# A change to a kernel

A Trainium2 kernel in Tile. Each change is traced through the code before it is run; then its result is given, and at the end why.

## The inputs

From the reference program:

~~~python
D_MODEL = 2048
BATCH = 1
SEQ = 256
DEPTH = 2
ATT_HEAD_DIM = 64
ATT_SLOTS = 8
DILATION_PAIRS = ((128, 1), (512, 4), (2048, 16))
N_DIL = len(DILATION_PAIRS)
ATT_HEADS = ATT_SLOTS * N_DIL
ATT_WIDTH = ATT_HEADS * ATT_HEAD_DIM
ATT_OUT = ATT_SLOTS * ATT_HEAD_DIM
SSD_HEAD_DIM = 64
SSD_INNER = D_MODEL // 2
SSD_HEADS = SSD_INNER // SSD_HEAD_DIM
SSD_GROUPS = 2
SSD_HPG = SSD_HEADS // SSD_GROUPS
SSD_STATE = 128
SSD_CONV = 5
SSD_CHUNK = 128
CONV_CH = SSD_INNER + 2 * SSD_GROUPS * SSD_STATE
POOL_WINDOWS = (2, 4, 8, 16)
POOL_GROUP = D_MODEL // 16
POOL_WIDTH = POOL_GROUP * len(POOL_WINDOWS)
MIX_WIDTH = ATT_OUT + SSD_INNER + POOL_WIDTH
IN_SIZES = (ATT_WIDTH, ATT_WIDTH, ATT_WIDTH, SSD_INNER, CONV_CH, 2 * SSD_HEADS, POOL_WIDTH)
IN_WIDTH = sum(IN_SIZES)
D_FF = -(-8 * D_MODEL // (3 * 256)) * 256
RMS_EPS = 1e-6
NEG_INF = -1e30
kernel_name = "hybrid_dilated_ssd_pool_encoder"
_drawn_inputs = setup_inputs
def setup_inputs(seed: int = 0) -> dict:
    key = jax.random.key(seed)
    ks = jax.random.split(key, 20)
    f32 = jnp.float32
    nrm = lambda k, shape, scale: jax.random.normal(k, shape, f32) * scale
    dt0 = jnp.exp(jax.random.uniform(ks[6], (DEPTH, 2, SSD_HEADS), f32) * (math.log(0.1) - math.log(0.001))
                  + math.log(0.001))
    return {
        "x": nrm(ks[0], (BATCH, SEQ, D_MODEL), 1.0),
        "norm1_w": 1.0 + nrm(ks[1], (DEPTH, D_MODEL), 0.02),
        "w_in": nrm(ks[2], (DEPTH, D_MODEL, IN_WIDTH), D_MODEL ** -0.5),
        "conv_w": nrm(ks[3], (DEPTH, SSD_CONV, CONV_CH), SSD_CONV ** -0.5),
        "conv_b": nrm(ks[4], (DEPTH, CONV_CH), 0.02),
        "dt_bias": dt0 + jnp.log(-jnp.expm1(-dt0)),
        "a_log": jnp.log(jax.random.uniform(ks[7], (DEPTH, 2, SSD_HEADS), f32, 1.0, 16.0)),
        "d_skip": 1.0 + nrm(ks[8], (DEPTH, SSD_HEADS), 0.02),
        "ssd_norm_w": 1.0 + nrm(ks[9], (DEPTH, SSD_INNER), 0.02),
        "pool_w": nrm(ks[10], (DEPTH, len(POOL_WINDOWS), POOL_GROUP, POOL_GROUP), POOL_GROUP ** -0.5),
        "pool_scale": 1.0 + nrm(ks[11], (DEPTH, POOL_WIDTH), 0.02),
        "w_out": nrm(ks[12], (DEPTH, MIX_WIDTH, D_MODEL), MIX_WIDTH ** -0.5),
        "norm2_w": 1.0 + nrm(ks[13], (DEPTH, D_MODEL), 0.02),
        "w_gate": nrm(ks[14], (DEPTH, D_MODEL, D_FF), D_MODEL ** -0.5),
        "w_up": nrm(ks[15], (DEPTH, D_MODEL, D_FF), D_MODEL ** -0.5),
        "w_down": nrm(ks[16], (DEPTH, D_FF, D_MODEL), D_FF ** -0.5),
        "final_norm_w": 1.0 + nrm(ks[17], (D_MODEL,), 0.02),
    }
def setup_inputs(seed=0):
    import zlib
    import numpy as np
    out = dict(_drawn_inputs(seed))
    spreads = {}
    factors = {'d_skip': 6.145,
     'ssd_norm_w': 3.456,
     'pool_scale': 5.417,
     'norm2_w': 3.356,
     'final_norm_w': 2.826}
    for name, (base, spread) in spreads.items():
        noise = np.random.default_rng([zlib.crc32(name.encode()), seed]).standard_normal(out[name].shape)
        drawn = base * np.exp(spread * noise) if base else spread * noise
        out[name] = __import__('jax').numpy.asarray(drawn.astype(out[name].dtype))
    for name, factor in factors.items():
        out[name] = (out[name] * factor).astype(out[name].dtype)
    return out
~~~

## The kernel

This version passes the check below. Parts that the changes do not touch are left out, as marked.

~~~python
from contextlib import ExitStack
import numpy as np
import concourse.bass as bass
import concourse.tile as tile
from concourse import mybir
F32 = mybir.dt.float32
F32R = mybir.dt.float32r
AF = mybir.ActivationFunctionType
ALU = mybir.AluOpType
L = 2
T = 256
KT = 16
D = 2048
DFF = 5632
PARTS = (4, 4, 3)
ATT = 1536
INNER = 1024
EPS = 1e-6
SLOT_D = [2.0 ** (-(s + 1) / 3.0) for s in range(8)]
GROUP_C = [2.0 ** (-8.0 * g / 3.0) for g in range(3)]
P_N1, P_N2, P_CW, P_CB, P_SN, P_PS, P_DT, P_NUM = 0, 16, 32, 92, 104, 112, 116, 118
C_U, C_ONE, C_LW, C_ID, C_QS, C_NUM = 0, 128, 256, 384, 512, 516
LEAD = 3
RAW_AHEAD = 2
HELD = 2
HEADS_AT = 6
CONV_ORDER = (8, 9, 10, 11, 0, 1, 2, 3, 4, 5, 6, 7)
MIX_ATT = (8, 9, 10, 14)
MIX_POOL = (15, 13, 12, 11)
def trunk(ctx, tc, xT, xin, wall, par, fin, dsk, plw, cst, dtab, rcnt, out):
    nc = tc.nc
    PE, ACT, DVE, POOL = nc.tensor, nc.scalar, nc.vector, nc.gpsimd
    const = ctx.enter_context(tc.tile_pool(name="const", bufs=1))
    xres = ctx.enter_context(tc.tile_pool(name="xres", bufs=2))
    rawp = ctx.enter_context(tc.tile_pool(name="rawp", bufs=3))
    hlp = ctx.enter_context(tc.tile_pool(name="hlp", bufs=LEAD + 2))
    s2 = ctx.enter_context(tc.tile_pool(name="s2", bufs=38))
    s1 = ctx.enter_context(tc.tile_pool(name="s1", bufs=10))
    pp = ctx.enter_context(tc.tile_pool(name="pp", bufs=4))
    ep = ctx.enter_context(tc.tile_pool(name="ep", bufs=8))
    sm = ctx.enter_context(tc.tile_pool(name="sm", bufs=2))
    accp = ctx.enter_context(tc.tile_pool(name="accp", bufs=4, space=bass.MemoryType.PSUM))
    auxp = ctx.enter_context(tc.tile_pool(name="auxp", bufs=4, space=bass.MemoryType.PSUM))
    drp = ctx.enter_context(tc.tile_pool(name="drp", bufs=2, space=bass.MemoryType.DRAM))
    ctx.enter_context(tc.manual_schedule())
    def t2(name, dt=F32):
        return s2.tile([128, 512], dt, tag="t2", name=name)
    def t1(name, dt=F32):
        return s1.tile([128, 256], dt, tag="t1", name=name)
    def t3(name, dt=F32):
        return ep.tile([128, 3, T], dt, tag="e", name=name)
    def bank(name):
        return auxp.tile([128, 512], F32, tag="aux", name=name)
    units = []
    off = 0
    def add(kind, l, j, n=KT, **kw):
        nonlocal off
        w = n * 128
        units.append(dict(kind=kind, l=l, j=j, n=n, w=w, src=wall[off:off + 128 * w].rearrange("(p w) -> p w", p=128), **kw))
        off += 128 * w
    def build_units():
        for l in range(L):
# ... lines 63 to 78 left out
            for n in range(HELD, 4):
                for q in range(4):
                    add("out", l, n, q=q, nq=4)
            f0 = 0
            for p, nf in enumerate(PARTS):
                for f in range(f0, f0 + nf):
                    for kind in ("gate", "up"):
                        for q in range(4):
                            add(kind, l, f, q=q, nq=4)
                for n in range(4):
                    for q in range(nf):
                        add("down", l, n, q=q, nq=nf, part=p, f0=f0)
                f0 += nf
    build_units()
    NU = len(units)
    raw = {}
    halves = {}
    def load(i):
        if i < NU:
            u = units[i]
            raw[i] = rawp.tile([128, 2048], F32, tag="raw", name="raw")[:, :u["w"]]
            if i == 0:
                for c in range(0, 2048, 512):
                    nc.sync.dma_start(raw[i][:, c:c + 512], u["src"][:, c:c + 512])
            else:
                nc.sync.dma_start(raw[i], u["src"])
    def prep(hx):
        i, h = divmod(hx, 2)
        if i >= NU:
            return
        n = units[i]["n"]
        s = slice(0, (n + 1) // 2 * 128) if h == 0 else slice((n + 1) // 2 * 128, n * 128)
        w = s.stop - s.start
        hi = hlp.tile([128, 1024], F32R, tag="hi", name="whi")[:, :w]
        lo = hlp.tile([128, 1024], F32R, tag="lo", name="wlo")[:, :w]
        q = 512 if i == 0 else 1024
        for c in range(0, w, q):
            e = min(c + q, w)
            r = raw[i][:, s.start + c:s.start + e]
            ACT.copy(hi[:, c:e], r)
            DVE.tensor_tensor(lo[:, c:e], r, hi[:, c:e].bitcast(F32), op=ALU.subtract)
        halves[hx] = (hi, lo)
    xs = [xres.tile([128, D], F32, tag="xs", name="xs") for _ in range(2)]
    xt = {}
    def x_load(k):
        for kk in range(k, k + 4, 2):
            t = t2("xt")
            nc.sync.dma_start(t.rearrange("p (a b) -> p a b", a=2), xT[:, kk:kk + 2])
            xt[kk], xt[kk + 1] = t[:, :T], t[:, T:]
    epst = const.tile([128, 1], F32, name="epst")
    DVE.memset(epst, EPS)
    warm = const.tile([128, 1], F32, name="warm")
    ACT.activation(warm, epst, AF.Square)
    pr = const.tile([128, L, P_NUM], F32, name="pr")
    nc.sync.dma_start(pr, par)
    for i in range(RAW_AHEAD):
        x_load(4 * i)
        load(i)
    cs = const.tile([128, C_NUM], F32, name="cs")
    ds = const.tile([128, L, 16], F32, name="ds")
    dtb = const.tile([128, 2, 512], F32, name="dtb")
    def const_load(n):
        if n == 0:
            nc.sync.dma_start(cs, cst)
        elif n == 12:
            for c in range(2):
                nc.sync.dma_start(xs[c], xin[c])
        elif n == 4:
            nc.gpsimd.dma_start(ds, dsk.partition_broadcast(128))
            nc.sync.dma_start(dtb, dtab)
    triU = cs[:, C_U:C_U + 128]
    triL = cs[:, C_LW:C_LW + 128]
    ones = cs[:, C_ONE:C_ONE + 128]
    ident = cs[:, C_ID:C_ID + 128]
    st = {}
    def xpair(k, l, off, v=None):
        if k == 0:
            st["xp"] = [None] * KT
        t = t2("xp", F32R)
        v = xt[k] if v is None else v
        w = pr[:, l, off + k:off + k + 1]
        ACT.activation(t[:, :T], v, AF.Copy, scale=w)
        DVE.scalar_tensor_tensor(t[:, T:], v, w, t[:, :T].bitcast(F32), op0=ALU.mult, op1=ALU.subtract)
        st["xp"][k] = t
    def residual(n, accs):
        for c in range(2):
            x = xs[c][:, n * 512:n * 512 + 512]
            DVE.tensor_tensor(x, x, accs[c], op=ALU.add)
    def squares(n):
        if n == 0:
            st["ssq"] = sm.tile([128, 8], F32, name="ssq", bufs=1)
        for c in range(2):
            q = t2("sq")
            ACT.activation(q, xs[c][:, n * 512:n * 512 + 512], AF.Square, accum_out=st["ssq"][:, c * 4 + n:c * 4 + n + 1])
    def xtrans_feat(n, l, off, half):
        p = bank("xf")
        for b in range(2):
            f = (4 * n + 2 * half + b) * 128
            for c in range(2):
                PE.transpose(p[:, b * T + c * 128:b * T + c * 128 + 128], xs[c][:, f:f + 128], ident)
                yield
        for b in range(2):
            xpair(4 * n + 2 * half + b, l, off, p[:, b * T:b * T + T])
    def rstd_cols():
        r = sm.tile([128, T + 4], F32, name="rbc", bufs=1)
        q = r[:, T:T + 2]
        DVE.tensor_reduce(q, st["ssq"].rearrange("p (c n) -> p c n", c=2), axis=mybir.AxisListType.X, op=ALU.add)
        ACT.activation(q, q, AF.Sqrt, scale=1.0 / D, bias=epst)
        DVE.reciprocal(q, q)
        st["r"] = r
    def rstd_rows():
        r = st["r"]
        p = bank("rr")
        for c in range(2):
            PE.matmul(p[:, c * 128:c * 128 + 128], lhsT=r[:, T + c:T + c + 1].to_broadcast([128, 128]), rhs=ident,
                      start=True, stop=True)
            yield
        ACT.copy(r[:, :T], p[:, :T])
    def rstd_parity():
        r = st["r"]
        p = bank("rp")
        for c in range(2):
            PE.matmul(p[:, c:c + 1], lhsT=r[:, c:T:2], rhs=ident[:, :1], start=True, stop=True)
            yield
        DVE.tensor_copy(r[:, T + 2:T + 4], p[:, :2])
    def sqacc(k):
        if k == 0:
            st["sa"] = t1("sa")
            ACT.activation(st["sa"], xt[0], AF.Square)
        else:
            q = t1("sq")
            ACT.activation(q, xt[k], AF.Square)
            (DVE if k == KT - 1 else POOL).tensor_tensor(st["sa"], st["sa"], q, op=ALU.add)
    def stats_pe():
        p = bank("ss")
        sa = st["sa"]
        PE.matmul(p[:, :T], lhsT=ones, rhs=sa, start=True, stop=True)
        for c in range(2):
            PE.matmul(p[:, T + c:T + c + 1], lhsT=sa[:, c * 128:(c + 1) * 128], rhs=ones[:, :1],
                      start=True, stop=True)
            PE.matmul(p[:, T + 2 + c:T + 3 + c], lhsT=sa[:, c::2], rhs=ones[:, :1], start=True, stop=True)
        r = sm.tile([128, T + 4], F32, name="rbc", bufs=1)
        ACT.activation(r, p[:, :T + 4], AF.Sqrt, scale=1.0 / D, bias=epst)
        DVE.reciprocal(r, r)
        st["r"] = r
    def comb(acc, name="cd"):
        c = t1("cc")
        ACT.copy(c, acc[:, T:])
        d = t1(name)
        DVE.tensor_tensor(d, acc[:, :T], c, op=ALU.add)
        return d
    def weights(i, k):
        nh = (units[i]["n"] + 1) // 2
        hi, lo = halves[2 * i + k // nh]
        c = slice((k % nh) * 128, (k % nh) * 128 + 128)
        return hi[:, c], lo[:, c]
    def mm_tile(acc, w, rhs, first, last):
        hi, lo = w
        if not last:
            PE.matmul(acc, lhsT=hi, rhs=rhs, start=first, stop=False)
            side_slot()
        PE.matmul(acc[:, T:], lhsT=lo, rhs=rhs[:, :T], start=False, stop=False)
        side_slot()
        if last:
            PE.matmul(acc, lhsT=hi, rhs=rhs, start=False, stop=True)
    def mm_feature(i, operand, n, mid):
        acc = accp.tile([128, 512], F32, tag="acc", name="acc")
        for k in range(n):
            mid(k)
            mm_tile(acc, weights(i, k), operand(k), k == 0, k == n - 1)
        del halves[2 * i], halves[2 * i + 1]
        return acc
    def mm_token(i, operand, parity, mid):
# ... lines 252 to 254 left out
        if q == 0:
            st["tacc", key] = [accp.tile([128, 512], F32, tag="acc", name="acc") for _ in range(2)]
# ... lines 257 to 278 left out
    def at(step, fn, *a, pos=6):
        sched.setdefault(step, []).append((pos, fn, a))
    active = []
    def run_side(step, k):
        todo = [t for t in sched.get(step, []) if t[0] == k]
        if todo:
            sched[step] = [t for t in sched[step] if t[0] != k]
            if not sched[step]:
                del sched[step]
        for _, fn, a in todo:
            g = fn(*a)
            if g is not None:
                active.append(g)
    def side_slot():
        if active:
            try:
                next(active[0])
            except StopIteration:
                active.pop(0)
                side_slot()
    def side_flush():
        while active:
            side_slot()
    def dt_evac(l, acc):
        S = st["ssd"]
# ... lines 304 to 313 left out
        S.update(xv=x, w=w, u=u, ln=ln, ev=e, da=da)
    def dt_exp(l):
        S = st["ssd"]
        w = S["w"]
        ACT.activation(w[:32], w[:32], AF.Exp)
        ea = sm.tile([128, 1], F32, name="ea")
        ACT.activation(ea[:32], pr[:32, l, P_DT + 1:P_DT + 2], AF.Exp)
        S["ea"] = ea
    def dt_ln():
        S = st["ssd"]
        u, ln = S["u"], S["ln"]
        DVE.tensor_scalar(u[:32], S["w"][:32], 1.0, None, op0=ALU.add)
        ACT.activation(ln[:32], u[:32], AF.Ln)
    def dt_fin():
        S = st["ssd"]
        x, w, u, ea, ln, e, da = (S.pop(n) for n in ("xv", "w", "u", "ea", "ln", "ev", "da"))
        DVE.tensor_scalar(e[:32], u[:32], -1.0, None, op0=ALU.add)
        DVE.tensor_tensor(e[:32], w[:32], e[:32], op=ALU.subtract)
        DVE.reciprocal(u[:32], u[:32])
        DVE.tensor_tensor(e[:32], e[:32], u[:32], op=ALU.mult)
        DVE.tensor_tensor(e[:32], e[:32], ln[:32], op=ALU.add)
        dt = w
        DVE.scalar_tensor_tensor(dt[:32], x[:32], 0.0, e[:32], op0=ALU.max, op1=ALU.add)
        DVE.tensor_scalar(da[:32], dt[:32], ea[:32], -1.0, op0=ALU.mult, op1=ALU.mult)
        S["dt"], S["da"] = dt, da
    def dt_cols():
        S = st["ssd"]
        p = bank("dtp")
        for n, src in enumerate((S["dt"], S["da"])):
            for c in range(2):
                o = (2 * n + c) * 32
                PE.transpose(p[:, o:o + 32], src[:32, c * 128:(c + 1) * 128], ident[:32, :32])
                yield
        dc = sm.tile([128, 4, 32], F32, name="dcol")
        DVE.tensor_copy(dc, p[:, :128].rearrange("p (a b) -> p a b", a=4))
        S["dcol"] = dc
        del S["dt"], S["da"]
    def cumsums():
        S = st["ssd"]
# ... lines 353 to 371 left out
        ac = sm.tile([128, 2, 32], F32, name="acol")
        DVE.tensor_copy(ac, p[:, :64].rearrange("p (a b) -> p a b", a=2))
        nb = sm.tile([128, 32], F32, name="nbias")
# ... lines 375 to 378 left out
        dr = drp.tile([16, 512], F32, name="rowd")
        nc.gpsimd.dma_start(dr, rows[:16])
        S.update(ac=ac, nb=nb, dr=dr)
    def conv(l, j, acc):
        S = st["ssd"]
        d = comb(acc)
        pad = pp.tile([128, 272], F32, tag="pad", name="pad")
        POOL.memset(pad[:, 0:2], 0.0)
        POOL.memset(pad[:, T + 2:T + 4], 0.0)
        POOL.tensor_tensor(pad[:, 2:T + 2], d, st["r"][:, :T], op=ALU.mult)
        S["pad", j] = pad
    def conv_tap0(l, j):
        S = st["ssd"]
        a = t1("cv")
        w = P_CW + 5 * j
        ACT.activation(a, S["pad", j][:, 0:T], AF.Copy, scale=pr[:, l, w:w + 1])
        S["cv", j] = a
    def conv_taps(l, j):
        S = st["ssd"]
        pad, a = S.pop(("pad", j)), S["cv", j]
        w = P_CW + 5 * j
        for m in range(1, 5):
            DVE.scalar_tensor_tensor(a, pad[:, m:m + T], pr[:, l, w + m:w + m + 1], a, op0=ALU.mult, op1=ALU.add)
    def conv_silu(l, j):
        S = st["ssd"]
        if j < 8:
            o = t1("xf")
            S["xf", j] = o
        else:
            g = (j - 8) % 2
            if j < 10:
                S["bc", g] = t2("bc")
            o = S["bc", g][:, (j - 8) // 2 * T:(j - 8) // 2 * T + T]
        ACT.activation(o, S.pop(("cv", j)), AF.Silu, bias=pr[:, l, P_CB + j:P_CB + j + 1])
    def cb(g):
        S = st["ssd"]
# ... lines 415 to 426 left out
    def xtrans(j):
        S = st["ssd"]
        xf = S.pop(("xf", j))
# ... lines 430 to 440 left out
    def row_load(h):
        S = st["ssd"]
        t = t2("rowb")
        nc.gpsimd.dma_start(t, S["dr"][h].partition_broadcast(128))
        S["row", h] = t
    def decay(h):
        S = st["ssd"]
        row = S.pop(("row", h))
        e = t3("e").rearrange("p a (c b) -> p (a c) b", c=2)
        ac = S["ac"]
        f, b = h, 16 + h
        POOL.tensor_scalar(e[:, 0], row[:, 0:128], ac[:, 0, f:f + 1], 0.0, op0=ALU.subtract, op1=ALU.min)
        POOL.tensor_scalar(e[:, 2], row[:, 128:256], ac[:, 1, f:f + 1], 0.0, op0=ALU.subtract, op1=ALU.min)
        POOL.tensor_scalar(e[:, 3], row[:, 256:384], ac[:, 0, b:b + 1], 0.0, op0=ALU.subtract, op1=ALU.min)
        POOL.tensor_scalar(e[:, 5], row[:, 384:512], ac[:, 1, b:b + 1], 0.0, op0=ALU.subtract, op1=ALU.min)
        S["e", h] = (e, row)
    def decay_exp(h):
        S = st["ssd"]
        e, row = S["e", h]
        nb = S["nb"]
        f, b = h, 16 + h
        ACT.activation(e[:, 1], row[:, 128:256], AF.Exp, bias=nb[:, f:f + 1])
        ACT.activation(e[:, 4], row[:, 256:384], AF.Exp, bias=nb[:, b:b + 1])
        for o in (0, 3):
            v = e[:, o:o + 3:2]
            ACT.activation(v, v, AF.Exp)
        S["e", h] = e
    def gmat(h):
        S = st["ssd"]
# ... lines 470 to 473 left out
        def stt(o, s, msk):
            DVE.scalar_tensor_tensor(o, o, s, msk, op0=ALU.mult, op1=ALU.mult)
# ... lines 476 to 481 left out
    def ymm(h):
        S = st["ssd"]
# ... lines 484 to 495 left out
    def z_evac(g, accs):
        S = st["ssd"]
        for c in range(2):
            z = t2("zs")
            ACT.activation(z, accs[c], AF.Silu, scale=st["r"][:, T + c:T + c + 1])
            S["z", c, g] = z
    def gate_skip(l, g):
        S = st["ssd"]
        for c in range(2):
            x = S["x", c, g].rearrange("p (h e) -> p h e", h=8)
            POOL.tensor_tensor(x, x, ds[:, l, g * 8:g * 8 + 8].to_broadcast([128, 8, 64]), op=ALU.mult)
    def gate_mul(g):
        S = st["ssd"]
        ss = S["ss", g] = sm.tile([128, 2], F32, name="yss")
        for c in range(2):
            x, z = S.pop(("x", c, g)), S["z", c, g]
            DVE.tensor_tensor(x, S["y", g][c], x, op=ALU.add)
            DVE.tensor_tensor(z, z, x, op=ALU.mult)
            ACT.activation(x, z, AF.Square, accum_out=ss[:, c:c + 1])
        S.pop(("y", g))
    def gate_norm(g):
        S = st["ssd"]
        q = sm.tile([128, 2], F32, name="ysq")
        ACT.activation(q, S.pop(("ss", g)), AF.Sqrt, scale=1.0 / 512, bias=epst)
        rr = sm.tile([128, 2], F32, name="yr")
        DVE.reciprocal(rr, q)
        for c in range(2):
            z = S["z", c, g]
            DVE.tensor_scalar(z, z, rr[:, c:c + 1], None, op0=ALU.mult)
    def gate2(l, g, half):
        S = st["ssd"]
        p = bank("yt")
        for b in range(2):
            o = (2 * half + b) * 128
            for c in range(2):
                PE.transpose(p[:, b * T + c * 128:b * T + c * 128 + 128], S["z", c, g][:, o:o + 128], ident)
                yield
        for b in range(2):
            kt = g * 4 + 2 * half + b
            t = t2("mix", F32R)
            w = pr[:, l, P_SN + kt:P_SN + kt + 1]
            v = p[:, b * T:(b + 1) * T]
            ACT.activation(t[:, :T], v, AF.Copy, scale=w)
            DVE.scalar_tensor_tensor(t[:, T:], v, w, t[:, :T].bitcast(F32), op0=ALU.mult, op1=ALU.subtract)
            st["mix"][kt] = t
        if half == 1:
            for c in range(2):
                del S["z", c, g]
    def v_evac(g, accs):
        for c in range(2):
            t = t2("v")
            col = T + c if g == 0 else T + 2 + c
            ACT.activation(t, accs[c], AF.Copy, scale=st["r"][:, col:col + 1])
            st["v", g, c] = t
    def qk_evac(pair, m, acc):
        if m % 3 == 0:
            st["qk", pair, m // 3] = t3("qk")
        d = comb(acc)
        o = st["qk", pair, m // 3][:, m % 3]
        if m < 3:
            DVE.scalar_tensor_tensor(o, d, cs[:, C_QS + pair:C_QS + pair + 1], st["r"][:, :T],
                                     op0=ALU.mult, op1=ALU.mult)
        else:
            DVE.tensor_tensor(o, d, st["r"][:, :T], op=ALU.mult)
    def att_a(pair, c):
        q, k = st["qk", pair, 0], st["qk", pair, 1]
        p = [bank("sc") for _ in range(2)]
        for o, n, m in ((0, T, 0), (T, 128, 1), (T + 128, 128, 2)):
            for sl in range(2):
                a = slice(64 * sl, 64 * sl + 64)
                PE.matmul(p[sl][:, o:o + n], lhsT=q[a, m, c::2], rhs=k[a, m] if m == 0 else k[a, m, c::2],
                          start=True, stop=True)
        if c == 1:
            del st["qk", pair, 0], st["qk", pair, 1]
        for sl in range(2):
            s = t2("s")
            mx = sm.tile([128, 4], F32, tag="mx", name="mx", bufs=6)
            DVE.tensor_tensor_reduce(s, p[sl], dtb[:, c], scale=SLOT_D[2 * pair + sl], scalar=-3e38, op0=ALU.add,
                                     op1=ALU.max, accum_out=mx[:, 0:1])
            DVE.tensor_scalar(mx[:, 1:2], mx[:, 0:1], -1.0, None, op0=ALU.mult)
            ACT.activation(s, s, AF.Exp, bias=mx[:, 1:2], accum_out=mx[:, 2:3])
            st["p", pair, sl, c] = (s, mx)
    def att_n(pair, c):
        for sl in range(2):
            s, mx = st["p", pair, sl, c]
            DVE.reciprocal(mx[:, 3:4], mx[:, 2:3])
            DVE.tensor_scalar(s, s, mx[:, 3:4], None, op0=ALU.mult)
            st["p", pair, sl, c] = s
    def att_b(pair, sl, c):
        s = st["p", pair, sl, c]
        p = bank("pt")
        for b in range(4):
            PE.transpose(p[:, b * 128:b * 128 + 128], s[:, b * 128:b * 128 + 128], ident)
            yield
        t = t2("pts")
        ACT.copy(t, p)
        st["p", pair, sl, c] = t
    def att_c(pair, c):
        if c == 0:
            st["op", pair] = bank("op")
        p = st["op", pair]
        pt = [st.pop(("p", pair, sl, c)) for sl in range(2)]
        vs = (st["v", 0, 0], st["v", 0, 1], st["v", 1, c], st["v", 2, c])
        for b in range(4):
            for sl in range(2):
                h = (2 * pair + sl) * 64
                PE.matmul(p[64 * sl:64 * sl + 64, c * 128:c * 128 + 128], lhsT=vs[b][:, h:h + 64],
                          rhs=pt[sl][:, b * 128:b * 128 + 128], start=(b == 0), stop=(b == 3))
        del pt
        if c == 0:
            return
        del st["op", pair]
        t = t2("mix", F32R)
        pv = p[:, :T].rearrange("p (c j) -> p j c", c=2)
        hv = t[:, :T].rearrange("p (j c) -> p j c", c=2)
        lv = t[:, T:].rearrange("p (j c) -> p j c", c=2)
        ACT.copy(hv, pv)
        DVE.tensor_tensor(lv, pv, hv.bitcast(F32), op=ALU.subtract)
        st["mix"][MIX_ATT[pair]] = t
        if pair == 3:
            for g in range(3):
                for c in range(2):
                    del st["v", g, c]
    def pool_load(l):
        t = t2("plw")
        nc.gpsimd.dma_start(t, plw[l])
        st["plw"] = t
        st["rc"] = [t2("rc") for _ in range(2)]
        for n in range(2):
            nc.gpsimd.dma_start(st["rc"][n], rcnt[n].partition_broadcast(128))
    def pool_evac(g, acc):
        d = comb(acc)
        up = pp.tile([128, 272], F32, tag="pad", name="pad")
        POOL.memset(up[:, 0:8], 0.0)
        POOL.memset(up[:, T + 8:T + 16], 0.0)
        DVE.tensor_tensor(up[:, 8:T + 8], d, st["r"][:, :T], op=ALU.mult)
        a = up
        lo, hi = 0, 272
        for m in range(g + 1):
            b = pp.tile([128, 272], F32, tag="pad2", name="pad2", bufs=2)
            sh = (1, 0) if m == 0 else (1 << (m - 1), 1 << (m - 1))
            lo, hi = lo + sh[0], hi - sh[1]
            POOL.tensor_tensor(b[:, lo:hi], a[:, lo - sh[0]:hi - sh[0]], a[:, lo + sh[1]:hi + sh[1]], op=ALU.add)
            a = b
        m = t1("pm")
        POOL.tensor_tensor(m, a[:, 8:T + 8], st["rc"][g // 2][:, (g % 2) * T:(g % 2) * T + T], op=ALU.mult)
        POOL.tensor_tensor(m, m, up[:, 8:T + 8], op=ALU.subtract)
        st["pm", g] = m
    def pool_mm(l, g):
        m = st.pop(("pm", g))
        p = bank("pl")
        PE.matmul(p[:, :T], lhsT=st["plw"][:, g * 128:g * 128 + 128], rhs=m, start=True, stop=True)
        yield
        t = t2("mix", F32R)
        w = pr[:, l, P_PS + g:P_PS + g + 1]
        ACT.activation(t[:, :T], p[:, :T], AF.Copy, scale=w)
        DVE.scalar_tensor_tensor(t[:, T:], p[:, :T], w, t[:, :T].bitcast(F32), op0=ALU.mult, op1=ALU.subtract)
        st["mix"][MIX_POOL[g]] = t
        if g == 0:
            del st["plw"], st["rc"]
    def ff_up(f, accs):
        st["fv"] = []
        for c in range(2):
            v = t2("fv")
            DVE.scalar_tensor_tensor(v, accs[c], st["r"][:, T + c:T + c + 1], st["sg"][c], op0=ALU.mult, op1=ALU.mult)
            st["fv"].append(v)
        del st["sg"]
    def ff_trans(f, half, fv):
        p = bank("ft")
        for b in range(2):
            o = (2 * half + b) * 128
            for c in range(2):
                PE.transpose(p[:, b * T + c * 128:b * T + c * 128 + 128], fv[c][:, o:o + 128], ident)
                yield
        for b in range(2):
            t = t2("ffp", F32R)
            v = p[:, b * T:b * T + T]
            ACT.copy(t[:, :T], v)
            DVE.tensor_tensor(t[:, T:], v, t[:, :T].bitcast(F32), op=ALU.subtract)
            st["ff", 4 * f + 2 * half + b] = t
    def fin_load():
        st["fw"] = [t2("fw") for _ in range(4)]
        for n in range(4):
            nc.gpsimd.dma_start(st["fw"][n], fin[n * 512:n * 512 + 512].partition_broadcast(128))
    def fin_weight(n):
        for c in range(2):
            x = xs[c][:, n * 512:n * 512 + 512]
            POOL.tensor_tensor(x, x, st["fw"][n], op=ALU.mult)
    def final():
        q = sm.tile([128, 2], F32, name="fsq")
        DVE.tensor_reduce(q, st["ssq"].rearrange("p (c n) -> p c n", c=2), axis=mybir.AxisListType.X, op=ALU.add)
        ACT.activation(q, q, AF.Sqrt, scale=1.0 / D, bias=epst)
        r = sm.tile([128, 2], F32, name="fr")
        DVE.reciprocal(r, q)
        for c in range(2):
            x = xs[c][:, 1536:]
            DVE.scalar_tensor_tensor(x, x, r[:, c:c + 1], st["fw"][3], op0=ALU.mult, op1=ALU.mult)
            (nc.sync if c == 0 else nc.scalar).dma_start(out[c][:, 1536:], x)
        for c, a, b, on_act in ((0, 0, 512, True), (1, 0, 512, False), (0, 512, 1024, True), (1, 512, 1536, False),
                                (0, 1024, 1536, True)):
            x = xs[c][:, a:b]
            if on_act:
                ACT.activation(x, x, AF.Copy, scale=r[:, c:c + 1])
            else:
                DVE.tensor_scalar(x, x, r[:, c:c + 1], None, op0=ALU.mult)
            nc.sync.dma_start(out[c][:, a:b], x)
    def evac(i, acc):
        u = units[i]
        kind, l, j = u["kind"], u["l"], u["j"]
        if kind == "dt":
# ... lines 706 to 710 left out
            at(i + 7, cumsums)
            st["mix"] = [None] * 16
        elif kind == "xbc":
            conv(l, j, acc)
# ... lines 715 to 722 left out
            if j == HEADS_AT:
                b = i + 2
                for h in range(16):
                    at(b + h - (0 if h == 0 else 1), row_load, h, pos="a")
                    at(b + h + 1, decay, h, pos="a")
                    at(b + h + 1, decay_exp, h, pos="b")
# ... lines 729 to 737 left out
        elif kind == "z":
            if j == 3:
                st["ssd"] = {}
            if j % 4 == 3:
                if i == 3:
                    at(i + 2, z_evac, 0, acc, pos="c")
                else:
                    z_evac(j // 4, acc)
        elif kind == "v":
            if j % 4 == 3:
                v_evac(j // 4, acc)
        elif kind == "qk":
            pair, m = divmod(j, 6)
            qk_evac(pair, m, acc)
            if m == 5:
                b = i + 3 if pair == 0 else i + 2
                for c in range(2):
                    at(b + c, att_a, pair, c, pos=13)
                    at(b + c + 1, att_n, pair, c, pos="a")
                    for sl in range(2):
                        at(b + c + 1, att_b, pair, sl, c, pos=5)
                    at(b + c + 2, att_c, pair, c, pos=2)
        elif kind == "u":
            if j == 3:
                pass
            pool_evac(j, acc)
            at(i + 2, pool_mm, l, j, pos=11)
        elif kind == "out":
            residual(j, acc)
            squares(j)
            at(i + 2, xtrans_feat, j, l, P_N2, 0, pos=2)
            at(i + 2, xtrans_feat, j, l, P_N2, 1, pos=10)
            if j == 3:
                at(i + 3, rstd_cols, pos="b")
        elif kind == "gate":
            st["sg"] = []
            for c in range(2):
                s = t2("sg")
                ACT.activation(s, acc[c], AF.Silu, scale=st["r"][:, T + c:T + c + 1])
                st["sg"].append(s)
        elif kind == "up":
            ff_up(j, acc)
            fv = st.pop("fv")
            at(i + 2, ff_trans, j, 0, fv, pos=2)
            at(i + 2, ff_trans, j, 1, fv, pos=10)
        elif kind == "down":
            residual(j, acc)
            if u["part"] == len(PARTS) - 1:
                squares(j)
                if l + 1 < L:
                    at(i + 2, xtrans_feat, j, l + 1, P_N1, 0, pos=2)
                    at(i + 2, xtrans_feat, j, l + 1, P_N1, 1, pos=10)
                    if j == 3:
                        at(i + 3, rstd_cols, pos="b")
                        at(i + 4, rstd_rows, pos=2)
                        at(i + 5, rstd_parity, pos=2)
                else:
                    if j == 0:
                        ACT.activation(warm, epst, AF.Sqrt)
                        fin_load()
                    if j < 3:
                        fin_weight(j)
            if j == 3:
                for f in range(4 * u["f0"], 4 * (u["f0"] + u["nq"])):
                    del st["ff", f]
    for k in range(4):
        xpair(k, 0, P_N1)
    prep(0)
    prep(1)
    prev = None
    for i, u in enumerate(units):
        kind, l, j = u["kind"], u["l"], u["j"]
# ... lines 810 to 814 left out
        if i < 3:
            for k in range(4 * i + 4, 4 * i + 8):
                xpair(k, 0, P_N1)
        for h in (2 * i + 2, 2 * i + 3, 2 * i + 4):
            if 2 <= h < 8 and h == 2 * i + 4 or h > 8 and h == 2 * i + 2:
                continue
            prep(h)
        run_side(i, "b")
        if i < 4:
            for k in range(4 * i, 4 * i + 4):
                sqacc(k)
        if prev is not None:
            evac(i - 1, prev)
        run_side(i, "c")
        run_side(i, "d")
        if kind == "qk" and j == 12:
            pool_load(l)
        mid = lambda k, step=i: run_side(step, k)
        if kind in ("z", "v", "out", "gate", "up", "down"):
            if kind == "out":
                operand = lambda k: st["mix"][k]
            elif kind == "down":
                operand = lambda k, f0=u["f0"]: st["ff", 4 * f0 + k]
            else:
                operand = lambda k: st["xp"][k]
            prev = mm_token(i, operand, kind == "v" and j >= 4, mid)
        else:
            prev = mm_feature(i, lambda k: st["xp"][k], u["n"], mid)
        side_flush()
        assert i not in sched, (i, sched[i])
        if l == 0 and kind == "z" and j == 4:
            stats_pe()
            xt.clear()
    evac(NU - 1, prev)
    final()
def _constants():
    p = np.arange(128)
    c = np.zeros((128, C_NUM), np.float32)
    c[:, C_U:C_U + 128] = p[:, None] <= p[None, :]
    c[:, C_ONE:C_ONE + 128] = 1.0
    c[:, C_LW:C_LW + 128] = p[:, None] >= p[None, :]
    c[:, C_ID:C_ID + 128] = np.eye(128)
    for j in range(4):
        c[:64, C_QS + j] = 0.125 / SLOT_D[2 * j]
        c[64:, C_QS + j] = 0.125 / SLOT_D[2 * j + 1]
    d = np.full((128, 2, 512), -1e30, np.float64)
    for k in range(2):
        t = 2 * p + k
        s = np.arange(T)
        r = np.abs(t[:, None] - s[None, :])
        d[:, k, :T] = np.where(r <= 64, -r * GROUP_C[0], -1e30)
        r = np.abs(t[:, None] - t[None, :])
        d[:, k, T:T + 128] = np.where(r % 4 == 0, -r * GROUP_C[1], -1e30)
        d[:, k, T + 128:] = np.where(r % 16 == 0, -r * GROUP_C[2], -1e30)
    s = np.arange(T)
    n = [np.minimum(s + w // 2, T) - np.maximum(s - w // 2, 0) for w in (2, 4, 8, 16)]
    rc = (1.0 / np.stack(n)).astype(np.float32).reshape(2, 512)
    return c, d.astype(np.float32), rc
def _feature(w):
    k, n = w.shape[0] // 128, w.shape[1] // 128
    return w.reshape(k, 128, n, 128).transpose(2, 1, 0, 3).reshape(n, 128, k * 128)
def _token(w):
    q, n = w.shape[0] // 512, w.shape[1] // 512
    return w.reshape(q, 4, 128, n, 512).transpose(3, 0, 2, 1, 4).reshape(n, q, 128, 2048)
def _pack(inp):
    out = []
    put = lambda a: out.append(np.ascontiguousarray(a).reshape(-1))
    for l in range(L):
        w = inp["w_in"][l]
        q, k, v, z, xbc, dt, u = np.split(w, np.cumsum([ATT, ATT, ATT, INNER, 1536, 32])[:6], axis=1)
        put(_token(z))
        dtp = np.zeros((D, 128), np.float32)
        dtp[:, :32] = dt
        put(_feature(dtp))
        put(_feature(xbc)[list(CONV_ORDER)])
        put(_token(v))
        qf, kf = _feature(q), _feature(k)
        for p in range(4):
            put(qf[[p, 4 + p, 8 + p]])
            put(kf[[p, 4 + p, 8 + p]])
        put(_feature(u)[::-1])
        rows = [None] * KT
        for n in range(8):
            rows[n] = 4 + n
        for n in range(4):
            rows[MIX_ATT[n]] = n
            rows[MIX_POOL[n]] = 12 + n
        o = _token(inp["w_out"][l].reshape(KT, 128, D)[rows].reshape(D, D))
        for n in range(HELD):
            put(o[n][:3])
        for n in range(HELD):
            put(o[n][3])
        put(o[HELD:])
        g, up = _token(inp["w_gate"][l]), _token(inp["w_up"][l])
        gu = np.stack([g, up], axis=1)
        f0 = 0
        for n in PARTS:
            put(gu[f0:f0 + n])
            put(_token(inp["w_down"][l][f0 * 512:(f0 + n) * 512]))
            f0 += n
    return np.concatenate(out)
def kernel(**inputs):
    import concourse.bacc as bacc
    from concourse.bass_utils import run_bass_kernel_spmd
    inp = {k: np.ascontiguousarray(v) for k, v in inputs.items()}
    wall = _pack(inp)
    par = np.zeros((128, L, P_NUM), np.float32)
    for l in range(L):
        def cols(a):
            return a.reshape(-1, 128).T
        par[:, l, P_N1:P_N1 + 16] = cols(inp["norm1_w"][l])
        par[:, l, P_N2:P_N2 + 16] = cols(inp["norm2_w"][l])
        par[:, l, P_CW:P_CW + 60] = inp["conv_w"][l].reshape(5, 12, 128).transpose(2, 1, 0).reshape(128, 60)
        par[:, l, P_CB:P_CB + 12] = cols(inp["conv_b"][l])
        par[:, l, P_SN:P_SN + 8] = cols(inp["ssd_norm_w"][l])
        par[:, l, P_PS:P_PS + 4] = cols(inp["pool_scale"][l])
        par[:32, l, P_DT] = inp["dt_bias"][l].reshape(32)
        par[:32, l, P_DT + 1] = inp["a_log"][l].reshape(32)
    cst, dtab, rcnt = _constants()
    arrays = dict(
        xT=np.ascontiguousarray(inp["x"][0].reshape(T, KT, 128).transpose(2, 1, 0)),
        xin=inp["x"][0].reshape(2, 128, D), wall=wall, par=par,
        fin=inp["final_norm_w"],
        dsk=inp["d_skip"],
        plw=np.ascontiguousarray(inp["pool_w"].transpose(0, 2, 1, 3).reshape(L, 128, 512)),
        cst=cst, dtab=dtab, rcnt=rcnt,
    )
    nc = bacc.Bacc("TRN2", target_bir_lowering=False, num_devices=1)
    aps = [nc.dram_tensor(n, a.shape, mybir.dt.from_np(a.dtype), kind="ExternalInput").ap() for n, a in arrays.items()]
    aps.append(nc.dram_tensor("out", (2, 128, D), F32, kind="ExternalOutput").ap())
    with tile.TileContext(nc) as tc, ExitStack() as ctx:
        trunk(ctx, tc, *aps)
    r = run_bass_kernel_spmd(nc, [arrays], core_ids=[0])
    return np.ascontiguousarray(r.results[0]["out"].reshape(1, T, D))
~~~

## The check

Each version is built for the chip and then run in the instruction-level simulator with its race detector on. The run must end, and the outputs must be finite and agree with the reference within bounds. A version can fail by a data race, a semaphore race, a deadlock, NaN or inf, wrong values, a read of memory that it has not written, or a refusal by the build. The simulator fills memory that was never written with NaN and refuses most reads of bytes that still belong to an earlier tile. Tile gives a tile its slot at its first write; tiles of one tag take their slots in the order in which the code first writes them, while other ready work may be reordered; a deadlock over slots is found when the kernel is built.

## Change 1, to the kernel above

~~~diff
--- before.py
+++ after.py
@@ -49,6 +49,8 @@
         return s1.tile([128, 256], dt, tag="t1", name=name)
     def t3(name, dt=F32):
         return ep.tile([128, 3, T], dt, tag="e", name=name)
+    def t3f(name):
+        return t3(name).rearrange("p a b -> p (a b)")[:, :512]
     def bank(name):
         return auxp.tile([128, 512], F32, tag="aux", name=name)
     units = []
@@ -160,6 +162,15 @@
         ACT.activation(t[:, :T], v, AF.Copy, scale=w)
         DVE.scalar_tensor_tensor(t[:, T:], v, w, t[:, :T].bitcast(F32), op0=ALU.mult, op1=ALU.subtract)
         st["xp"][k] = t
+    def move(v, d):
+        for a in range(4):
+            for b in range(4):
+                DVE.transpose(d[32 * b:32 * b + 32, 128 * a:128 * a + 128],
+                              v[32 * a:32 * a + 32, 128 * b:128 * b + 128])
+    def turned(d, m):
+        return d.rearrange("p (a m j) -> p m a j", a=4, m=4)[:, m]
+    def cols(t):
+        return t.rearrange("p (a j) -> p a j", a=4)
     def residual(n, accs):
         for c in range(2):
             x = xs[c][:, n * 512:n * 512 + 512]
@@ -170,15 +181,25 @@
         for c in range(2):
             q = t2("sq")
             ACT.activation(q, xs[c][:, n * 512:n * 512 + 512], AF.Square, accum_out=st["ssq"][:, c * 4 + n:c * 4 + n + 1])
-    def xtrans_feat(n, l, off, half):
-        p = bank("xf")
-        for b in range(2):
-            f = (4 * n + 2 * half + b) * 128
+    def x_turn(n):
+        st["xd", n] = [t3f("xd") for _ in range(2)]
+        for c in range(2):
+            move(xs[c][:, n * 512:n * 512 + 512], st["xd", n][c])
+    def x_split(n, l, off, half):
+        if n == 0 and half == 0:
+            st["xp"] = [None] * KT
+        for m in (2 * half, 2 * half + 1):
+            k = 4 * n + m
+            t = t2("xp", F32R)
+            w = pr[:, l, off + k:off + k + 1]
             for c in range(2):
-                PE.transpose(p[:, b * T + c * 128:b * T + c * 128 + 128], xs[c][:, f:f + 128], ident)
-                yield
-        for b in range(2):
-            xpair(4 * n + 2 * half + b, l, off, p[:, b * T:b * T + T])
+                v = turned(st["xd", n][c], m)
+                hi, lo = (cols(t[:, o + c * 128:o + c * 128 + 128]) for o in (0, T))
+                ACT.activation(hi, v, AF.Copy, scale=w)
+                DVE.scalar_tensor_tensor(lo, v, w, hi.bitcast(F32), op0=ALU.mult, op1=ALU.subtract)
+            st["xp"][k] = t
+        if half:
+            del st["xd", n]
     def rstd_cols():
         r = sm.tile([128, T + 4], F32, name="rbc", bufs=1)
         q = r[:, T:T + 2]
@@ -560,11 +581,11 @@
     def att_a(pair, c):
         q, k = st["qk", pair, 0], st["qk", pair, 1]
         p = [bank("sc") for _ in range(2)]
-        for o, n, m in ((0, T, 0), (T, 128, 1), (T + 128, 128, 2)):
+        for o, n, m in ((0, 2, 0), (2, 1, 1), (3, 1, 2)):
             for sl in range(2):
                 a = slice(64 * sl, 64 * sl + 64)
-                PE.matmul(p[sl][:, o:o + n], lhsT=q[a, m, c::2], rhs=k[a, m] if m == 0 else k[a, m, c::2],
-                          start=True, stop=True)
+                PE.matmul(p[sl].rearrange("p (b m i) -> p m b i", b=4, m=4)[:, o:o + n], lhsT=q[a, m, c::2],
+                          rhs=k[a, m] if m == 0 else k[a, m, c::2], start=True, stop=True)
         if c == 1:
             del st["qk", pair, 0], st["qk", pair, 1]
         for sl in range(2):
@@ -580,16 +601,9 @@
             s, mx = st["p", pair, sl, c]
             DVE.reciprocal(mx[:, 3:4], mx[:, 2:3])
             DVE.tensor_scalar(s, s, mx[:, 3:4], None, op0=ALU.mult)
-            st["p", pair, sl, c] = s
-    def att_b(pair, sl, c):
-        s = st["p", pair, sl, c]
-        p = bank("pt")
-        for b in range(4):
-            PE.transpose(p[:, b * 128:b * 128 + 128], s[:, b * 128:b * 128 + 128], ident)
-            yield
-        t = t2("pts")
-        ACT.copy(t, p)
-        st["p", pair, sl, c] = t
+            d = t3f("pts")
+            move(s, d)
+            st["p", pair, sl, c] = d
     def att_c(pair, c):
         if c == 0:
             st["op", pair] = bank("op")
@@ -600,7 +614,7 @@
             for sl in range(2):
                 h = (2 * pair + sl) * 64
                 PE.matmul(p[64 * sl:64 * sl + 64, c * 128:c * 128 + 128], lhsT=vs[b][:, h:h + 64],
-                          rhs=pt[sl][:, b * 128:b * 128 + 128], start=(b == 0), stop=(b == 3))
+                          rhs=turned(pt[sl], b), start=(b == 0), stop=(b == 3))
         del pt
         if c == 0:
             return
@@ -654,25 +668,25 @@
         if g == 0:
             del st["plw"], st["rc"]
     def ff_up(f, accs):
-        st["fv"] = []
+        st["fd"] = []
         for c in range(2):
             v = t2("fv")
             DVE.scalar_tensor_tensor(v, accs[c], st["r"][:, T + c:T + c + 1], st["sg"][c], op0=ALU.mult, op1=ALU.mult)
-            st["fv"].append(v)
+            d = t3f("fd")
+            move(v, d)
+            st["fd"].append(d)
         del st["sg"]
-    def ff_trans(f, half, fv):
-        p = bank("ft")
-        for b in range(2):
-            o = (2 * half + b) * 128
+    def ff_split(f, half):
+        for m in (2 * half, 2 * half + 1):
+            t = t2("ffp", F32R)
             for c in range(2):
-                PE.transpose(p[:, b * T + c * 128:b * T + c * 128 + 128], fv[c][:, o:o + 128], ident)
-                yield
-        for b in range(2):
-            t = t2("ffp", F32R)
-            v = p[:, b * T:b * T + T]
-            ACT.copy(t[:, :T], v)
-            DVE.tensor_tensor(t[:, T:], v, t[:, :T].bitcast(F32), op=ALU.subtract)
-            st["ff", 4 * f + 2 * half + b] = t
+                v = turned(st["fd"][c], m)
+                hi, lo = (cols(t[:, o + c * 128:o + c * 128 + 128]) for o in (0, T))
+                ACT.copy(hi, v)
+                DVE.tensor_tensor(lo, v, hi.bitcast(F32), op=ALU.subtract)
+            st["ff", 4 * f + m] = t
+        if half:
+            del st["fd"]
     def fin_load():
         st["fw"] = [t2("fw") for _ in range(4)]
         for n in range(4):
@@ -754,8 +768,6 @@
                 for c in range(2):
                     at(b + c, att_a, pair, c, pos=13)
                     at(b + c + 1, att_n, pair, c, pos="a")
-                    for sl in range(2):
-                        at(b + c + 1, att_b, pair, sl, c, pos=5)
                     at(b + c + 2, att_c, pair, c, pos=2)
         elif kind == "u":
             if j == 3:
@@ -765,8 +777,9 @@
         elif kind == "out":
             residual(j, acc)
             squares(j)
-            at(i + 2, xtrans_feat, j, l, P_N2, 0, pos=2)
-            at(i + 2, xtrans_feat, j, l, P_N2, 1, pos=10)
+            x_turn(j)
+            at(i + 2, x_split, j, l, P_N2, 0, pos=2)
+            at(i + 2, x_split, j, l, P_N2, 1, pos=8)
             if j == 3:
                 at(i + 3, rstd_cols, pos="b")
         elif kind == "gate":
@@ -777,16 +790,16 @@
                 st["sg"].append(s)
         elif kind == "up":
             ff_up(j, acc)
-            fv = st.pop("fv")
-            at(i + 2, ff_trans, j, 0, fv, pos=2)
-            at(i + 2, ff_trans, j, 1, fv, pos=10)
+            at(i + 2, ff_split, j, 0, pos=2)
+            at(i + 2, ff_split, j, 1, pos=8)
         elif kind == "down":
             residual(j, acc)
             if u["part"] == len(PARTS) - 1:
                 squares(j)
                 if l + 1 < L:
-                    at(i + 2, xtrans_feat, j, l + 1, P_N1, 0, pos=2)
-                    at(i + 2, xtrans_feat, j, l + 1, P_N1, 1, pos=10)
+                    x_turn(j)
+                    at(i + 2, x_split, j, l + 1, P_N1, 0, pos=2)
+                    at(i + 2, x_split, j, l + 1, P_N1, 1, pos=8)
                     if j == 3:
                         at(i + 3, rstd_cols, pos="b")
                         at(i + 4, rstd_rows, pos=2)
@@ -869,7 +882,11 @@
     s = np.arange(T)
     n = [np.minimum(s + w // 2, T) - np.maximum(s - w // 2, 0) for w in (2, 4, 8, 16)]
     rc = (1.0 / np.stack(n)).astype(np.float32).reshape(2, 512)
+    d = d.reshape(128, 2, 4, 4, 32).transpose(0, 1, 3, 2, 4).reshape(128, 2, 512)
     return c, d.astype(np.float32), rc
+def _order(n):
+    f = np.arange(n).reshape(n // 512, 4, 4, 32)
+    return f.transpose(0, 2, 1, 3).reshape(n)
 def _feature(w):
     k, n = w.shape[0] // 128, w.shape[1] // 128
     return w.reshape(k, 128, n, 128).transpose(2, 1, 0, 3).reshape(n, 128, k * 128)
@@ -880,7 +897,7 @@
     out = []
     put = lambda a: out.append(np.ascontiguousarray(a).reshape(-1))
     for l in range(L):
-        w = inp["w_in"][l]
+        w = inp["w_in"][l][_order(D)]
         q, k, v, z, xbc, dt, u = np.split(w, np.cumsum([ATT, ATT, ATT, INNER, 1536, 32])[:6], axis=1)
         put(_token(z))
         dtp = np.zeros((D, 128), np.float32)
@@ -905,12 +922,12 @@
         for n in range(HELD):
             put(o[n][3])
         put(o[HELD:])
-        g, up = _token(inp["w_gate"][l]), _token(inp["w_up"][l])
+        g, up = _token(inp["w_gate"][l][_order(D)]), _token(inp["w_up"][l][_order(D)])
         gu = np.stack([g, up], axis=1)
         f0 = 0
         for n in PARTS:
             put(gu[f0:f0 + n])
-            put(_token(inp["w_down"][l][f0 * 512:(f0 + n) * 512]))
+            put(_token(inp["w_down"][l][f0 * 512:(f0 + n) * 512][_order(n * 512)]))
             f0 += n
     return np.concatenate(out)
 def kernel(**inputs):
@@ -922,8 +939,8 @@
     for l in range(L):
         def cols(a):
             return a.reshape(-1, 128).T
-        par[:, l, P_N1:P_N1 + 16] = cols(inp["norm1_w"][l])
-        par[:, l, P_N2:P_N2 + 16] = cols(inp["norm2_w"][l])
+        par[:, l, P_N1:P_N1 + 16] = cols(inp["norm1_w"][l][_order(D)])
+        par[:, l, P_N2:P_N2 + 16] = cols(inp["norm2_w"][l][_order(D)])
         par[:, l, P_CW:P_CW + 60] = inp["conv_w"][l].reshape(5, 12, 128).transpose(2, 1, 0).reshape(128, 60)
         par[:, l, P_CB:P_CB + 12] = cols(inp["conv_b"][l])
         par[:, l, P_SN:P_SN + 8] = cols(inp["ssd_norm_w"][l])
@@ -932,7 +949,7 @@
         par[:32, l, P_DT + 1] = inp["a_log"][l].reshape(32)
     cst, dtab, rcnt = _constants()
     arrays = dict(
-        xT=np.ascontiguousarray(inp["x"][0].reshape(T, KT, 128).transpose(2, 1, 0)),
+        xT=np.ascontiguousarray(inp["x"][0][:, _order(D)].reshape(T, KT, 128).transpose(2, 1, 0)),
         xin=inp["x"][0].reshape(2, 128, D), wall=wall, par=par,
         fin=inp["final_norm_w"],
         dsk=inp["d_skip"],
~~~

### Trace

1. The diff, hunk by hunk.
   - `t3f` gives a 512-column view of an `ep` tile, tag `e`, 8 slots.
   - `move`, `turned`, `cols` are new: 16 `DVE.transpose` calls, then strided views.
   - `xtrans_feat` (PE, `bank("xf")`) becomes `x_turn` plus `x_split`, with two `xd` tiles in tag `e`.
   - `att_a` scatters scores inside each `sc` bank. `att_n` moves into `pts` (tag `e`), and `att_b` with `bank("pt")` goes. `att_c` reads `turned(pt[sl], b)`.
   - `ff_up` moves into `fd` (tag `e`). `ff_split` replaces `ff_trans` and `bank("ft")`.
   - `evac` schedules the new functions, half 1 at `pos=8` in place of 10.
   - On the host, `_order` permutes rows of `w_in`, `w_gate`, `w_up`, `w_down`, both norm weights and the columns of `x` for `xT`; `dtab` gets its own reshape and transpose.

2. What does `move` write? Each call takes `v[32a:32a+32, 128b:128b+128]` to `d[32b:32b+32, 128a:128a+128]`. The Trainium skill's VectorE page says its transpose works on independent 32×32 blocks. Block m then gives d[32b+i, 128a+32m+j] = v[32a+j, 128b+32m+i]. First trip a=b=0 fills partitions 0-31, columns 0-127; a=1, b=2 fills partitions 64-95, columns 128-255; the last fills 96-127, 384-511. All 128×512 words are written, so no later read finds NaN there.

3. Does `turned` pick matching columns? `"p (a m j) -> p m a j"` at m reads columns 128a+32m+j, in order a, j, which is token 32a+j. Partition 32b+i holds feature 128b+32m+i of the 512 block. Thus k-tile 4n+m contains, at partition 32b+i, feature 512n+128b+32m+i.

4. Host order. `_order` reshapes to (block, b, m, i) and transposes to (block, m, b, i). Position 512n+128m+32b+i therefore holds 512n+128b+32m+i. This is the same mapping. It is applied to `w_in` rows, `w_gate` and `w_up` rows and both norm weights, and `xT` gets it too, so layer 0's `xpair` agrees with `pr`. `sqacc` sums over all features and is indifferent to order. `xin`, `fin` and the columns of `w_out` and `w_down` remain natural, as `xs` is natural. `w_out` rows feed from `mix`, whose features come by `gate2`, `pool_mm` and `att_c`, not through `move`; leaving them alone is right.

5. `w_down` is sliced per part and permuted with `_order(n * 512)`, for n = 4, 4, 3. Each 512 block is one f, and `ff_split` stores tile `4 * f + m`. For the last part, 1536 rows reshape to (3,4,4,32). The values agree.

6. Attention order. `p[sl].rearrange("p (b m i) -> p m b i")[:, o:o+n]` places key m·128+32b+i at column 128b+32m+i. The first product has o=0, n=2, 256 columns; the others have 128 at m=2 and m=3. All 512 columns of each bank are covered. `dtab`, reshaped (m,b,i) and transposed to (b,m,i), is in the same order, so the add and max pair up. After `move`, partition 32b+i under `turned(., m)` is key m·128+32b+i, row 32b+i of `vs[m]`. The sum over keys in `att_c` is unchanged.

7. Does the scattered output break PSUM accumulation? All three products per bank carry `start=True, stop=True`, so none accumulates. By the Trainium skill's PSUM page a first matmul clears status bits, not data, so earlier columns survive. The two `sl` row tiles write different tiles `p[0]`, `p[1]`, hence different banks. The output has partition plus three free dims of steps 32, 128, 1, still within one bank.

8. Operand shapes of the matmuls: out `[128, n, 4, 32]` against rhs `[64, 128n]`, and out `[64, 128]` against rhs `[128, 4, 32]`. Element counts agree at 256, 128 and 128. Whether the builder wants equal rank is not settled by a printed line; the Trainium skill does not say. This is a residual doubt rather than a failure.

9. Engine legality. `DVE.transpose` has one SBUF input, so the two-input quadrant hazard does not arise, and starts are at 0/32/64/96. ACT and DVE in `x_split` and `ff_split` read SBUF and write through `cols`, so shapes `[128,4,32]` match on all operands. `hi.bitcast(F32)` reads what ACT has just written; the dependency is tracked by Tile. F32R operands are still produced by rounding writes.

10. Can tag `e` run out at 8? Take a pair whose m=5 is unit i, with b=i+2. Step i+2: two `qk` tiles plus the next pair's first, 3. Step i+3 "a": two `pts`, 5; `att_a` c=1 at pos 13 ends the old `qk`, 3. Step i+4 "a": two more `pts`, 5; `att_c` at pos 2 returns to 3. Step i+5: next `qk` 1, 4, then 2. Pair 0 with b=i+3 peaks at 6 in step i+5.

11. Do decay tiles overlap? Their heads start at b = i+2 after conv j=6 and end with `decay` at i+18. If 12 v units then follow, as `v_evac` with j up to 11 suggests, pair 0's first `pts` come at about i+23, after them. `gmat` and `ymm`, which read `e`, are partly left out, and so is `build_units`, so that gap rests on the schedule shown.

12. `xd`: with `HELD = 2`, out n=0 and n=1 finish in neighbouring units U, U+1. Step U+1 holds 2, step U+2 holds 4 before `x_split(0,…,1)` at pos 8. Then n=2 and n=3 come four units apart. `fd`: two per up unit, consumed at i+2, next up eight units later; `st["fd"]` is not overwritten while wanted. No point needs more than 8.

13. Tag `t2` loses `pts`, and `fv` now ends at its `move`. `xp` and `ffp` tiles are first written at pos 2 and 8 rather than after PE transposes; `mix` 16 plus `xp` 12 at the out stage and `ffp` 16 plus `xp` 16 plus 4 at the up stage lie below 38. The aux banks lose three users.

14. Is `pos=8` ever passed to `mid`? `mm_token` is left out. The passing schedule uses 2, 10 and 11 in token units and 6 by default, which suggests all 16 positions, and a miss would trip `assert i not in sched`. This cannot be closed by a printed line.

15. Timing of consumers. Last out unit i: `x_split(3, …)` runs in step i+2, while xp[12..15] are first needed by the gate's fourth quarter, unit i+4. Last up with nf=3: split at i+2, first use of that f at unit i+3. For pts, `att_n` at b+c+1 precedes `att_c` at b+c+2. Each order holds.

16. Weighing: no fault was found in mapping, coverage, slots or order. The riskiest new access is the `turned` read, closed in the `x` and `ff` paths by `f.transpose(0, 2, 1, 3)` matching `move`. Left over are the rank rule for matmul and the unseen position 8. The forecast is that the version passes.

Verdict before the run: it passes the check (chance of passing: 79 in 100).

### Result

The version passed the check.

## Why change 1 passed

A near version deadlocked:

~~~text
DeadlockException: Deadlock detected!
Tile pts_3134 (needed by I-3135, InstDMACopy from kernel.py::166) is waiting for a slot of tag 't2' of pool 's2' (bufs=38); all of that tag's slots are held by mix_2248, mix_2251, mix_2325, mix_2328, mix_2803, mix_2806, mix_2905, mix_2908, mix_2922, plw_2952, pv_3061, pv_3065, rc_2954, rc_2955, s_3116, s_3121, v_1610, v_1612, v_1837, v_1839, v_2063, v_2065, xp_118, xp_121, xp_124, xp_127, xp_149, xp_152, xp_155, xp_158, xp_212, xp_215, xp_218, xp_221, xp_270, xp_273, xp_276, xp_279.
If the tiles on a line above must be live at the same time, raise bufs= for their tag or give some of them another tag.
[cut]
~~~

From that version to this one (the hunks that bear on the fault; 5 others are left out):

~~~diff
--- before.py
+++ after.py
@@ -50,4 +50,6 @@
     def t3(name, dt=F32):
         return ep.tile([128, 3, T], dt, tag="e", name=name)
+    def t3f(name):
+        return t3(name).rearrange("p a b -> p (a b)")[:, :512]
     def bank(name):
         return auxp.tile([128, 512], F32, tag="aux", name=name)
@@ -164,6 +166,6 @@
         for a in range(4):
             for b in range(4):
-                nc.sync.dma_start(d[32 * b:32 * b + 32, 128 * a:128 * a + 128],
-                                  v[32 * a:32 * a + 32, 128 * b:128 * b + 128])
+                DVE.transpose(d[32 * b:32 * b + 32, 128 * a:128 * a + 128],
+                              v[32 * a:32 * a + 32, 128 * b:128 * b + 128])
     def turned(d, m):
         return d.rearrange("p (a m j) -> p m a j", a=4, m=4)[:, m]
@@ -603,12 +601,7 @@
             s, mx = st["p", pair, sl, c]
             DVE.reciprocal(mx[:, 3:4], mx[:, 2:3])
-            v = t2("pv")
             DVE.tensor_scalar(s, s, mx[:, 3:4], None, op0=ALU.mult)
-            DVE.transpose(v, s)
-            st["p", pair, sl, c] = v
-    def att_b(pair, c):
-        for sl in range(2):
-            d = t2("pts")
-            move(st["p", pair, sl, c], d)
+            d = t3f("pts")
+            move(s, d)
             st["p", pair, sl, c] = d
     def att_c(pair, c):
@@ -780,6 +769,5 @@
                     at(b + c, att_a, pair, c, pos=13)
                     at(b + c + 1, att_n, pair, c, pos="a")
-                    at(b + c + 2, att_b, pair, c, pos="a")
-                    at(b + c + 2, att_c, pair, c, pos=10)
+                    at(b + c + 2, att_c, pair, c, pos=2)
         elif kind == "u":
             if j == 3:
~~~

The change could most easily have broken on slots. The deciding rule comes from the message: a tile waits while every slot of its tag is held.

The near version's list adds up to all 38 `t2` slots: 16 `xp`, 9 `mix`, 6 `v`, 2 `rc`, 1 `plw`, 2 `pv` and 2 `s`. `pts_3134` needed a 39th. The `pv` tiles are likely the c = 0 pair, which only the blocked `move` into `pts` would read. The two `s` tiles, likely c = 1, wait for an `att_n` listed after that `att_b`, which itself takes new `pv` tiles from `t2`.

This version drops `pv = t2(...)` and writes `d = t3f("pts")`, so the destination lies in tag `e`, and `att_n` moves straight from `s`. At the same point `t2` then holds the 34 others plus 2 `s`. `s` ends at its own `move`, before `att_a` with c = 1 makes the next ones. Tag `e` peaks at 6 of 8 in the attention steps. `xd` and `fd` are taken with `t3f` too, so they also lie in tag `e`.

Values hold in the `x` and `ff` paths because `f.transpose(0, 2, 1, 3)` in `_order` matches what `move` plus `turned` deliver, and in attention because the scattered scores and `dtab` are in the same order.

The trace in hindsight. The forecast was right. Steps 2 to 6 settled the mapping, and step 10's recounted peak of 6 of 8 `e` slots settled the new tag. 

Step 13 is thin: it totals `t2` at the out and up stages and only notes that `t2` "loses `pts`". It skips the attention stage, where the near version filled all 38.

Step 11 rested on the left-out `gmat`, `ymm` and `build_units`, step 14 on the left-out `mm_token`. The pass settles both here, and settles step 8's doubt: the build accepts the unequal ranks of the matmul operands, and position 8 is reached. Runs on the chip: not run.

To carry over. When a change routes a tile through an extra staging copy or to another tag, list every live tile of that tag at its fullest stage, including the staged source that cannot be freed until the copy is written.
